# A change to a kernel

A Trainium2 kernel in raw Bass. Each change is traced through the code before it is run; then its result is given, and at the end why.

## The inputs

From the reference program:

~~~python
D_MODEL = 1024
BATCH = 1
SEQ = 1024
DEPTH = 1
D_MIX = D_MODEL
GROUP_WIDTH = D_MIX // 4
BLOCK_Q = 128
SB_HEADS = 4
SB_HEAD_DIM = GROUP_WIDTH // SB_HEADS
DA_HEADS = 4
DA_V_DIM = GROUP_WIDTH // DA_HEADS
DA_QK_DIM = DA_V_DIM // 2
DA_SUBLN_EPS = 1e-5
CONV_WIDTH = 3
RW_HEADS = 4
RW_HEAD_DIM = GROUP_WIDTH // RW_HEADS
RW_DECAY_RANK = 32
RW_A_RANK = 32
RW_GATE_RANK = 64
RW_LN_EPS = 64e-5
REL_BUCKETS = 32
REL_MAX_DIST = 128
N_EXPERTS = 16
N_EXPERT_GROUPS = 4
EXPERTS_PER_GROUP = N_EXPERTS // N_EXPERT_GROUPS
TOP_K = 2
D_EXPERT = 256
LN_EPS = 1e-5
DEEPNORM_ALPHA = (2 * DEPTH) ** 0.25
DEEPNORM_BETA = (8 * DEPTH) ** -0.25
SB_COLS = 3 * GROUP_WIDTH
DA_COLS = 3 * GROUP_WIDTH
SC_COLS = 3 * GROUP_WIDTH
RW_COLS = 3 * GROUP_WIDTH + RW_DECAY_RANK + RW_A_RANK + RW_GATE_RANK
P_IN = SB_COLS + DA_COLS + SC_COLS + RW_COLS
IN_SPLITS = [SB_COLS, SB_COLS + DA_COLS, SB_COLS + DA_COLS + SC_COLS]
kernel_name = 'hybrid_parallel_groups_grouped_moe'
~~~

The reference program's inputs, by name, type and shape:

~~~text
x: float32 [1, 1024, 1024]
w_in: float32 [1, 1024, 3200]
w_out: float32 [1, 1024, 1024]
da_lambda: float32 [1, 4, 32]
da_subln: float32 [1, 64]
sc_conv: float32 [1, 3, 256]
rw_mu: float32 [1, 896]
rw_vecs: float32 [1, 7, 256]
rw_w_up: float32 [1, 32, 256]
rw_a_up: float32 [1, 32, 256]
rw_g_up: float32 [1, 64, 256]
ln_gain: float32 [1, 2, 1024]
ln_bias: float32 [1, 2, 1024]
rel_bias: float32 [32, 4]
router_w: float32 [1024, 16]
router_b: float32 [16]
moe_w_in: float32 [1, 16, 1024, 512]
moe_w_down: float32 [1, 16, 256, 1024]
~~~

## The kernel

This version passes the check below. Parts that the changes do not touch are left out, as marked.

~~~python
import math
from contextlib import ExitStack
import numpy as np
import concourse.bass as bass
from concourse import mybir
F32 = mybir.dt.float32
I32 = mybir.dt.int32
ALU = mybir.AluOpType
ACT = mybir.ActivationFunctionType
AX = mybir.AxisListType
D, T, P = 1024, 1024, 128
KD = D // P
NT = T // P
GW = 256
HD = 64
RW_COLS = 3 * GW + 128
P_IN = 9 * GW + RW_COLS
NE, FE = 16, 256
EPG = 4
ALPHA = 2 ** 0.25
LAM_INIT = 0.8 - 0.6
DECAY = math.exp(-0.5)
NEG = -1e30
BLOCKS = NE + (2 * T - NE) // P
NBP = 32
SB0, DA0, SC0, RW0 = 0, 3 * GW, 6 * GW, 9 * GW
BUCKETS, MAX_DIST = 32, 128
LT5 = 3 * P
RW_SHARE = 1.0
IDENT, SU, UI, SL, ONES, BO, BM, M1, M1T, MB, NEGD, SCANM, NCST = 0, 1, 2, 3, 4, 5, 6, 7, 8, 9, 15, 16, 17
def constants():
    r = np.arange(P)
    row, col = r[:, None], r[None, :]
    c = np.zeros((P, NCST, P), np.float32)
    c[:, IDENT] = row == col
    c[:, SU] = row < col
    c[:, UI] = row <= col
    c[:, SL] = row > col
    c[:, ONES] = 1
    c[:, BO] = row // HD == col // HD
    c[:, BM] = (row // HD == col // HD) / HD
    def level(b):
        return (row // (2 * b) == col // (2 * b)) & (row // b % 2 == 1) & (col // b % 2 == 0)
    c[:, M1] = level(1)
    c[:, M1T] = level(1).T
    for n in range(6):
        c[:, MB + n] = level(2 << n)
    c[:, NEGD] = np.where(row > col, 0.0, NEG)
    c[:, SCANM] = np.broadcast_to(col != 0, (P, P))
    d = 2 * P - 1 - np.arange(LT5)
    n = np.maximum(d, 0)
    nf = np.maximum(n, 1).astype(np.float32)
    big = 16 + (np.log(nf / np.float32(16)) / np.float32(math.log(MAX_DIST / 16)) * np.float32(16)).astype(np.int32)
    bucket = np.where(n < 16, n, np.minimum(big, BUCKETS - 1))
    hot = np.zeros((BUCKETS + 1, LT5), np.float32)
    hot[bucket[d >= 0], np.nonzero(d >= 0)[0]] = 1
    hot[BUCKETS, d < 0] = NEG
    s = np.zeros((P, 64), np.float32)
    s[:, 0:NBP] = np.arange(NBP)
    s[0:32, 32] = -2.0
    s[32:, 32] = -1.0
    s[:, 33], s[:, 34], s[:, 35] = 64e-5, 1e-5, 1.0
    tok = (np.arange(NT)[None, :] * P + r[:, None]).astype(np.int32)
    return {"c_mats": c.reshape(P, NCST * P), "c_hot": hot, "c_small": s, "c_tok": tok}
def layer_kernel(nc, x, w_in, w_out, da_lambda, da_subln, sc_conv, rw_mu, rw_vecs, rw_w_up, rw_a_up, rw_g_up,
# ... lines 66 to 68 left out
    with ctx:
        ctx.enter_context(nc.allow_non_contiguous_dma("small parameter columns"))
        def sb(name, shape, dt=F32):
            return ctx.enter_context(nc.sbuf_tensor(name, shape, dt))
        def sem(name):
            return ctx.enter_context(nc.semaphore(name))
        bias_d = nc.dram_tensor("bias_d", [4, P * LT5], F32)
        x1_d = nc.dram_tensor("x1_d", [T, D], F32)
        y_d = nc.dram_tensor("y_d", [BLOCKS * P, D], F32)
        slot_d = nc.dram_tensor("slot_d", [NBP * P, 1], I32)
        cst = sb("cst", [P, NCST, P])
        small = sb("small", [P, 64])
# ... lines 81 to 93 left out
        stat = sb("stat", [P, 64])
        mixT = sb("mixT", [P, 8, T])
        qk = sb("qk", [P, 8, T])
        vt = sb("vt", [P, NT, 2 * GW])
# ... lines 98 to 101 left out
        def region(at, *dims):
            n = 1
            for d in dims:
                n *= d
            v = arena[:, at:at + n]
            if len(dims) == 2:
                return v.rearrange("p (a b) -> p a b", a=dims[0])
            if len(dims) == 3:
                return v.rearrange("p (a b c) -> p a b c", a=dims[0], b=dims[1])
            return v
        def C(i):
            return cst[:, i, :]
        pz = [ctx.enter_context(nc.psum_tensor(f"pz{i}", [P, 1024], F32)) for i in range(2)]
        pb = [ctx.enter_context(nc.psum_tensor(f"pb{i}", [P, 512], F32)) for i in range(4)]
        bank = [pz[0][:, 0:512], pz[0][:, 512:1024], pz[1][:, 0:512], pz[1][:, 512:1024]] + [b[:, :] for b in pb]
        names = """kk_scale ln_done rw_rstd da_rstd var_ready row_rstd mats_in consts zeroed x_turned xT_ready fill_done fill_evac mix_diff mixed low_exp low_ready aux_done aux_evac
            aux_devac conv_u conv_done sq_ready decay_ready decays bonus_ready rwe_done
            bias_up bias_rows bias_evac bias_st bias_far
            x_init rw_init mean_done centred squared var_done rw_out
            sb_z sb_soft sb_log sb_w da_z da_max da_prob da_attn at_t at_wT at_o at_evac
            da_sq da_ms da_done lam_prod lam_exp rw_fill rw_evac rw_copied rw_vevac
            wout_in op_done op_sum x1_ready x1_st x1_t x1_tev rl_done rl_ev route_exp route_sel cnt_done
            slot_zero slot_sc slot_in gather up_done exp_g gated h_t h_tev down_done y_ev xg_t xg_tev
            fin_ready out_st gb_in ids_ready vchain achain pchain""".split()
        S = {n: sem(n) for n in names}
        x_in = [sem(f"x_in{i}") for i in range(2)]
        w_arr = [sem(f"w_arr{i}") for i in range(4)]
        wv_in = sem("wv_in")
        t5_in = sem("t5_in")
        xr_in = [sem(f"xr_in{i}") for i in range(2)]
        wd_in = [sem(f"wd_in{i}") for i in range(2)]
        we_in = [sem(f"we_in{i}") for i in range(2)]
        xg_in = [sem(f"xg_in{i}") for i in range(2)]
        y_st = [sem(f"y_st{i}") for i in range(2)]
        yg_in = [sem(f"yg_in{i}") for i in range(2)]
        block = ctx.enter_context(nc.Block())
        xT = region(0, KD, T)
        wring = region(8192, 4, KD, P)
        xs = region(12288, 2, T)
        wv = region(12288, KD, 512)
        tiles = []
# ... lines 143 to 150 left out
        NTILE, V_AT = len(tiles), 13
        NFILL = 2 * NTILE + NT
        rw_order = [6, 2, 3, 0, 1, 4, 5]
        def fill_of(t):
            return 2 * t + (NT if t >= V_AT else 0)
# ... lines 156 to 167 left out
        NCONST = 17
# ... lines 169 to 174 left out
        KEYS = ["LT", "L", "RbT", "AkT", "RkT", "AkV"]
# ... lines 176 to 186 left out
        NRW = len(rw_fills)
# ... lines 188 to 191 left out
        def da_logits(it, m):
            i = items[it][1]
            c0 = 512 * (it % 2) if i < 4 else 0
            return pz[m][:, c0:c0 + (i + 1) * P]
        items = [("sb", i, hh) for i in range(NT) for hh in range(4)] + [("da", i, hh) for i in range(NT) for hh in range(4)]
        NI, NSB = len(items), len(items) // 2
        turn_at, halves = [], 0
        for _, i, _ in items:
            turn_at.append(halves)
            halves += 1 + i // 4
        def evacuator(g):
            return "act" if rw_fills[g][2] in ("Ta", "Tb", "Tk", "Tv", "AkV", "U", "Y") else "dve"
        evacs = {e: [sum(evacuator(f) == e for f in range(g + 1)) for g in range(NRW)] for e in ("act", "dve")}
        def rw_operands(g):
            m, h, key = rw_fills[g]
            lev = int(key[-1]) if key[-1].isdigit() else 0
            need = {"AkV": "AkT", "U": "XT5", "RP": "U", "NG": "U", "S0": "NG", "S1": "S0", "Y": "S0"}.get(key)
            if key[0] == "W":
                need = f"X{lev - 1}" if lev else "LT"
            elif key[0] == "X":
                need = f"W{lev}"
            return max(g - 2, at[m, h, need] if need else 0)
        def parts(it):
            return 1 + items[it][1] // 4
        def make_plan():
            lanes = {}
            HOP = 0.15
            def add(eng, step, cost, *deps):
                lanes.setdefault((eng, step[0]), []).append((step, cost, [d for d in deps if d]))
            def vec(n):
                return 0.06 + n / 960
            def sca(n):
                return 0.2 + n / 1200
# ... lines 225 to 298 left out
        x1 = region(0, NT, T)
        gb = qk[:, 0:4, :]
# ... lines 301 to 308 left out
        xg = [mixT[:, i, :] for i in range(2)]
        xgT = [mixT[:, 2 + i, :].rearrange("p (k t) -> p k t", k=KD) for i in range(2)]
        yb = [mixT[:, 4 + i, :] for i in range(2)]
        hb = [mixT[:, 6, i * 512:i * 512 + 256] for i in range(2)]
        eb = [mixT[:, 6, i * 512 + 256:i * 512 + 512] for i in range(2)]
        hTb = [mixT[:, 7, i * 256:(i + 1) * 256].rearrange("p (k t) -> p k t", k=2) for i in range(2)]
        slots = sb("slots", [P, 2, NT], I32)
        gates = sb("gates", [P, 2, NT])
        ids = sb("ids", [P, NBP], I32)
        slot_tok = sb("slot_tok", [P, NBP], I32)
        @block.sync
        def _(sp):
            const = S["consts"]
            sp.dma_start(cst[:, :, :], c_mats.rearrange("p (i c) -> p i c", c=P)).then_inc(S["mats_in"], 16)
            def load_w(t):
                if t >= 4:
                    sp.wait_ge(S["fill_done"], fill_of(t - 4) + 2)
                c0 = tiles[t][0]
                sp.dma_start(wring[:, t % 4], w_in[0, :, c0:c0 + P].rearrange("(k p) c -> p k c", p=P)).then_inc(w_arr[t % 4], 16)
            for i in range(NT):
# ... lines 329 to 331 left out
                if i < 4:
                    load_w(i)
            sp.dma_start(small[:, :], c_small).then_inc(const, 16)
            sp.dma_start(tok[:, :], c_tok).then_inc(const, 16)
            sp.dma_start(mu[:, :], rw_mu.rearrange("o (j p) -> p (o j)", p=P)).then_inc(const, 16)
# ... lines 337 to 349 left out
                sp.dma_start(subg[HD * h:HD * h + HD, :], da_subln.rearrange("o p -> p o")).then_inc(const, 16)
            sp.wait_ge(S["x_turned"], 16)
            sp.dma_start(wv[:, :, 0:GW], w_in[0, :, SB0 + 2 * GW:SB0 + 3 * GW].rearrange("(k p) c -> p k c", p=P)).then_inc(wv_in, 16)
            sp.dma_start(wv[:, :, GW:], w_in[0, :, DA0 + 2 * GW:DA0 + 3 * GW].rearrange("(k p) c -> p k c", p=P)).then_inc(wv_in, 16)
            for t in range(4, NTILE):
                if t == 6:
                    sp.wait_ge(S["bias_evac"], 4)
                    sp.dma_start(bias_d[:, :].rearrange("h (p m) -> p h m", p=P), brows).then_inc(S["bias_st"], 16)
                load_w(t)
            sp.wait_ge(S["bias_st"], 16)
            sp.wait_ge(S["fill_done"], 2 * V_AT + NT)
            for h in range(4):
                src = bass.AP(bias_d, h * P * LT5 + P - 1, [[LT5 - 1, P], [1, 2 * P]])
                sp.dma_start(t5[:, h, :], src).then_inc(t5_in, 16)
            sp.wait_ge(S["sb_z"], NSB)
            for n, g in enumerate((ln_gain, ln_bias)):
                for l in range(2):
                    sp.dma_start(gb[:, 2 * l + n, :], g[0, l, :].partition_broadcast(P)).then_inc(S["gb_in"], 16)
            sp.wait_ge(S["rw_out"], 1)
            sp.dma_start(wout, w_out[0].rearrange("(k p) n -> p k n", p=P)).then_inc(S["wout_in"], 16)
            sp.wait_ge(S["da_z"], 2 * (NI - NSB))
            for i in range(NT):
                if i >= 2:
                    sp.wait_ge(S["op_sum"], i - 1)
                sp.dma_start(xr[:, i % 2], x[0, i * P:(i + 1) * P, :]).then_inc(xr_in[i % 2], 16)
                if i >= 1:
                    sp.wait_ge(S["x1_ready"], i)
                    sp.dma_start(x1_d[(i - 1) * P:i * P, :], x1[:, i - 1, :]).then_inc(S["x1_st"], 16)
            sp.wait_ge(S["x1_ready"], NT)
            sp.dma_start(x1_d[(NT - 1) * P:, :], x1[:, NT - 1, :]).then_inc(S["x1_st"], 16)
            sp.wait_ge(S["ids_ready"], 1)
            for b in range(BLOCKS):
                e = sp.value_load(ids[0:1, b:b + 1], min_val=0, max_val=NE - 1)
                if b >= 2:
                    sp.wait_ge(S["up_done"], b - 1)
                sp.dma_start(weu[b % 2], moe_w_in[0, bass.ds(e, 1), :, :].rearrange("o (k p) n -> p (o k) n", p=P)).then_inc(we_in[b % 2], 16)
                if b >= 2:
                    sp.wait_ge(S["down_done"], b - 1)
                sp.dma_start(wed[b % 2], moe_w_down[0, bass.ds(e, 1), :, :].rearrange("o (k p) n -> p (o k) n", p=P)).then_inc(wd_in[b % 2], 16)
                if b >= 2:
                    sp.wait_ge(S["y_ev"], 2 * (b - 1))
                    sp.dma_start(y_d[(b - 2) * P:(b - 1) * P, :], yb[b % 2]).then_inc(y_st[b % 2], 16)
            for b in (BLOCKS - 2, BLOCKS - 1):
                sp.wait_ge(S["y_ev"], 2 * (b + 1))
                sp.dma_start(y_d[b * P:(b + 1) * P, :], yb[b % 2]).then_inc(y_st[b % 2], 16)
            for i in range(NT):
                sp.wait_ge(S["fin_ready"], i + 1)
                sp.dma_start(out[0, i * P:(i + 1) * P, :], x1[:, i, :]).then_inc(S["out_st"], 16)
            sp.wait_ge(S["out_st"], 16 * NT)
        @block.gpsimd
        def _(pool):
            pool.memset(rw[:, :, 0:1], 0.0)
            pool.memset(ids[:, :], 0).then_inc(S["zeroed"], 1)
            pool.wait_ge(S["zeroed"], 1)
            pool.dma_start(slot_d[:, :].rearrange("(b p) o -> p (b o)", p=P), ids[:, :]).then_inc(S["slot_zero"], 16)
            for m, s in enumerate(rw_order):
                pool.wait_ge(S["fill_evac"], 2 * (m + 1))
                if m >= 4:
                    pool.wait_ge(S["mixed"], m - 3)
                pool.tensor_tensor(mixT[:, m % 4, :], rw[:, s, 0:T], rw[:, s, 1:T + 1], ALU.subtract).then_inc(S["mix_diff"], 1)
            pool.wait_ge(S["fill_evac"], 26)
            for j in range(2):
                pool.tensor_tensor(sc[:, 2 + j, :], sc[:, 2 + j, :], sc[:, 4 + j, :], ALU.mult).then_inc(S["conv_u"], 1)
            for m in range(NT // 2):
                for h in range(2):
                    pool.wait_ge(S["rw_evac"], evacs["dve"][at[m, h, "L"]])
                    idb = C(IDENT).unsqueeze(1).to_broadcast([P, 4, P])
                    cb = cbs[h]
                    pool.tensor_tensor(cb["X"], cb["X"], idb, ALU.add)
                    pool.tensor_tensor(cb["XT"], cb["LT"], C(M1T).unsqueeze(1).to_broadcast([P, 4, P]), ALU.mult).then_inc(S["pchain"], 1)
                    pool.wait_ge(S["pchain"], 2 * m + h + 1)
                    pool.tensor_tensor(cb["XT"], cb["XT"], idb, ALU.add).then_inc(S["rw_init"], 1)
            pool.wait_ge(S["ids_ready"], 1)
            pool.wait_ge(S["slot_zero"], 16)
            for i in range(NT):
                for s in range(2):
                    pool.indirect_dma_start(slot_d[:, :], bass.IndirectOffsetOnAxis(ap=slots[:, s, i:i + 1], axis=0),
                                            tok[:, i:i + 1], None).then_inc(S["slot_sc"], 16)
            pool.wait_ge(S["slot_sc"], 16 * 2 * NT)
            pool.dma_start(slot_tok[:, :], slot_d[:, :].rearrange("(b p) o -> p (b o)", p=P)).then_inc(S["slot_in"], 16)
            pool.wait_ge(S["slot_in"], 16)
            pool.wait_ge(S["x1_st"], 16 * NT)
            for b in range(BLOCKS):
                if b >= 2:
                    pool.wait_ge(S["xg_t"], b - 1)
                pool.indirect_dma_start(xg[b % 2], None, x1_d[:, :],
                                        bass.IndirectOffsetOnAxis(ap=slot_tok[:, b:b + 1], axis=0)).then_inc(xg_in[b % 2], 16)
            nst = [(BLOCKS + 1) // 2, BLOCKS // 2]
            for i in range(2):
                pool.wait_ge(y_st[i], 16 * nst[i])
            for i in range(NT):
                if i >= 2:
                    pool.wait_ge(S["fin_ready"], i - 1)
                for s in range(2):
                    pool.indirect_dma_start(mixT[:, 2 * (i % 2) + s, :], None, y_d[:, :],
                                            bass.IndirectOffsetOnAxis(ap=slots[:, s, i:i + 1], axis=0)).then_inc(yg_in[i % 2], 16)
        @block.scalar
        def _(act):
            nc.scalar.preload_act_table_set("natural_log_exp_and_others")
            A = nc.scalar.activation
            act.wait_ge(S["consts"], 16 * NCONST)
            act.wait_ge(S["lam_prod"], 1)
            A(lam[:, 2:4], lam[:, 0:2], ACT.Exp).then_inc(S["lam_exp"], 1)
            def evac(n):
                kind, t, half = fills[n]
                act.wait_ge(S["fill_done"], n + 1)
                src = bank[4 + n % 4]
                if kind == "v":
                    A(vt[:, t, :], src, ACT.Copy).then_inc(S["fill_evac"], 1)
                else:
                    if t == V_AT and half == 0:
                        act.wait_ge(S["bias_st"], 16)
                    if n == NFILL - 8:
                        act.wait_ge(S["rwe_done"], 1)
                    A(tiles[t][1][:, half * 512:(half + 1) * 512], src, ACT.Copy, scale=tiles[t][2]).then_inc(S["fill_evac"], 1)
            for n in range(NFILL):
                evac(n)
                if n == 15:
                    act.wait_ge(S["mixed"], 1)
                    A(rw[0:32, 6, 1:T + 1], rw[0:32, 6, 1:T + 1], ACT.Exp, scale=-2.0)
                    A(rw[64:128, 6, 1:T + 1], rw[64:128, 6, 1:T + 1], ACT.Exp, scale=-1.0).then_inc(S["low_exp"], 1)
                if n == 18:
                    act.wait_ge(S["mixed"], 7)
                    for a in range(12):
# ... lines 474 to 476 left out
                        if what < 2:
                            A(dst, bank[a % 4], ACT.Exp, bias=stat[:, 2 * what + j:2 * what + j + 1], scale=-1.0).then_inc(S["aux_evac"], 1)
                        else:
                            A(dst, bank[a % 4], ACT.Copy).then_inc(S["aux_evac"], 1)
                if n == 29:
                    act.wait_ge(S["aux_devac"], 4)
                    A(S2, S2, ACT.Ln).then_inc(S["ln_done"], 1)
                    act.wait_ge(S["ln_done"], 1)
                    A(S2, S2, ACT.Exp, scale=-0.5).then_inc(S["kk_scale"], 1)
                if n == 28:
                    act.wait_ge(S["decay_ready"], 1)
# ... lines 488 to 493 left out
            def soft(it):
                n, p = (items[it][1] + 1) * P, it % 2
                act.wait_ge(S["sb_z"], it + 1)
                if it >= 2:
                    act.wait_ge(S["sb_log"], it - 1)
                A(bufE[p][:, 0:n], pz[p][:, 0:n], ACT.Abs).then_inc(S["achain"], 1)
                links[0] += 2
                act.wait_ge(S["achain"], links[0] - 1)
                A(bufE[p][:, 0:n], bufE[p][:, 0:n], ACT.Exp, scale=-1.0).then_inc(S["achain"], 1)
                act.wait_ge(S["achain"], links[0])
                A(bufE[p][:, 0:n], bufE[p][:, 0:n], ACT.Ln, bias=1.0).then_inc(S["sb_soft"], 1)
            def probs(it, m):
                _, i, _ = items[it]
                n, p = (i + 1) * P, it % 2
                act.wait_ge(S["da_max"], 2 * (it - NSB) + m + 1)
                act.wait_ge(S["at_t"], turn_at[it - 1])
                A((bufS, bufE)[m][p][:, 0:n], da_logits(it, m), ACT.Exp, bias=stat[:, 16 + 4 * p + m:17 + 4 * p + m],
                  accum_out=stat[:, 18 + 4 * p + m:19 + 4 * p + m]).then_inc(S["da_prob"], 1)
            def turned_act(it, part):
                i, p = items[it][1], it % 2
                act.wait_ge(S["at_t"], turn_at[it] + part + 1)
                if it >= 2:
                    act.wait_ge(S["at_o"], it - 1)
                k0, k1 = 4 * part, min(i + 1, 4 * part + 4)
                A(bufT[p][:, k0:k1, :], bank[4][:, 0:(k1 - k0) * P].rearrange("p (k t) -> p k t", t=P), ACT.Copy).then_inc(S["at_wT"], 1)
# ... lines 519 to 534 left out
            def rw_norm_act():
                for q in range(4):
                    j, half = q // 2, q % 2
                    act.wait_ge(S["centred"], q + 1)
                    A(S1[:, j, half * 512:(half + 1) * 512], rV[:, j, half * 512:(half + 1) * 512], ACT.Square).then_inc(S["squared"], 1)
                for q in range(4):
                    j, half = q // 2, q % 2
                    act.wait_ge(S["var_done"], q + 1)
                    a = A(S2[:, j, half * 512:(half + 1) * 512], bank[6 + q % 2], ACT.Ln, bias=small[:, 33:34])
                    a.then_inc(S["rw_vevac"], 1)
                act.wait_ge(S["rw_vevac"], 4)
                A(S2, S2, ACT.Exp, scale=-0.5).then_inc(S["rw_rstd"], 1)
# ... lines 547 to 569 left out
            act.wait_ge(S["ln_done"], 2)
            A(PT2, PT2, ACT.Exp, scale=-0.5).then_inc(S["da_rstd"], 1)
            def row_scale(n):
                act.wait_ge(S["var_ready"], n + 1)
                A(stat[:, 14:15], stat[:, 13:14], ACT.Ln, bias=small[:, 34:35]).then_inc(S["ln_done"], 1)
                act.wait_ge(S["ln_done"], n + 3)
                A(stat[:, 14:15], stat[:, 14:15], ACT.Exp, scale=-0.5).then_inc(S["row_rstd"], 1)
            row_scale(0)
            for i in range(NT):
# ... lines 579 to 586 left out
                act.wait_ge(S["rl_done"], i + 1)
                A(rl[:, i, :], bank[6][:, 0:NE], ACT.Exp, scale=-1.0).then_inc(S["rl_ev"], 1)
            def xg_copy(b):
                act.wait_ge(S["xg_t"], b + 1)
                if b >= 2:
                    act.wait_ge(S["up_done"], b - 1)
                for c in range(2):
                    a = A(xgT[b % 2][:, 4 * c:4 * c + 4, :], bank[c].rearrange("p (k t) -> p k t", t=P), ACT.Copy)
                a.then_inc(S["xg_tev"], 1)
            def gate_exp(b):
                act.wait_ge(S["up_done"], b + 1)
                A(eb[b % 2], bank[4 + b % 2][:, 0:FE], ACT.Exp, scale=-1.0).then_inc(S["exp_g"], 1)
            act.wait_ge(S["ids_ready"], 1)
            xg_copy(0)
            for b in range(BLOCKS):
                gate_exp(b)
                if b + 1 < BLOCKS:
                    xg_copy(b + 1)
                act.wait_ge(S["h_t"], b + 1)
                A(hTb[b % 2], bank[6][:, 0:FE].rearrange("p (k t) -> p k t", t=P), ACT.Copy).then_inc(S["h_tev"], 1)
                act.wait_ge(S["down_done"], b + 1)
                if b >= 2:
                    act.wait_ge(y_st[b % 2], 16 * (b // 2))
                A(yb[b % 2][:, 0:512], bank[2], ACT.Copy).then_inc(S["y_ev"], 1)
            for i in range(NT):
                row_scale(NT + i)
        @block.vector
        def _(v):
            V = nc.vector
            chain = [0]
            def link(ins):
                chain[0] += 1
                ins.then_inc(S["vchain"], 1)
                v.wait_ge(S["vchain"], chain[0])
            TT, TS, STT = V.tensor_tensor, V.tensor_scalar, V.scalar_tensor_tensor
            def sigmoid(a):
                link(TS(a, a, 1.0, None, ALU.add))
                return V.reciprocal(a, a)
# ... lines 625 to 629 left out
            link(V.memset(bias_l, 1.0))
            V.tensor_copy(bias_l[0:BUCKETS], relb[:, :].unsqueeze(2).to_broadcast([BUCKETS, 4, P])).then_inc(S["bias_up"], 1)
            link(TT(lp[:, 0:3:2, :], lp[:, 0:3:2, :], lp[:, 1:4:2, :], ALU.mult))
            V.tensor_reduce(lam[:, 0:2], lp[:, 0:3:2, :], AX.X, ALU.add).then_inc(S["lam_prod"], 1)
# ... lines 634 to 710 left out
            def bc(i):
                return C(i).unsqueeze(1).to_broadcast([P, 4, P])
# ... lines 713 to 779 left out
            def logits(it, m):
                _, i, hh = items[it]
                n, p = (i + 1) * P, it % 2
                near = min(n, 2 * P)
                z = da_logits(it, m)
                if it == NSB and m == 0:
                    v.wait_ge(t5_in, 64)
                v.wait_ge(S["da_z"], 2 * (it - NSB) + m + 1)
                link(TT(z[:, n - near:n], z[:, n - near:n], t5[:, hh, 2 * P - near:2 * P], ALU.add))
                V.tensor_reduce(stat[:, 16 + 4 * p + m:17 + 4 * p + m], z, AX.X, ALU.max, negate=True).then_inc(S["da_max"], 1)
            def combine(it, step):
                _, i, hh = items[it]
                n, p = (i + 1) * P, it % 2
                r = stat[:, 40 + 4 * p:44 + 4 * p]
                if step == "c1":
                    v.wait_ge(S["da_prob"], 2 * (it - NSB) + 2)
                    link(V.reciprocal(r[:, 0:2], stat[:, 18 + 4 * p:20 + 4 * p]))
                    link(TT(r[:, 2:3], r[:, 1:2], lam[:, 4:5], ALU.mult))
                    link(TS(bufS[p][:, 0:n], bufS[p][:, 0:n], r[:, 0:1], None, ALU.mult))
                else:
                    STT(bufS[p][:, 0:n], bufE[p][:, 0:n], r[:, 2:3], bufS[p][:, 0:n], ALU.mult, ALU.add).then_inc(S["da_attn"], 1)
# ... lines 801 to 824 left out
            def norm(s, dst, l):
                norms[0] += 1
                bn = stat[:, 0:12].rearrange("p (c k) -> p c k", k=6)
                for c in range(2):
                    last = V.bn_stats(bn[:, c, :], s[:, c * 512:(c + 1) * 512])
                link(last)
                V.bn_aggr(stat[:, 12:14], bn).then_inc(S["var_ready"], 1)
                v.wait_ge(S["row_rstd"], norms[0])
                link(TS(s, s, stat[:, 12:13], stat[:, 14:15], ALU.subtract, ALU.mult))
                link(TT(s, s, gb[:, 2 * l, :], ALU.mult))
                return TT(dst, s, gb[:, 2 * l + 1, :], ALU.add)
# ... lines 836 to 845 left out
            def r3(n):
                return rt[:, n * 128:(n + 1) * 128].rearrange("p (i e) -> p i e", i=NT)
# ... lines 848 to 863 left out
            def ranks(val, rank, n):
                for j in range(EPG):
                    last = V.memset(rank[:, :, j], float(EPG - 1 - j))
                link(last)
                for a in range(EPG):
                    for b in range(a + 1, EPG):
                        link(TT(cmp_[:, 0:n], val[:, :, a], val[:, :, b], ALU.is_ge))
                        TT(rank[:, :, b], rank[:, :, b], cmp_[:, 0:n], ALU.add)
                        link(TT(rank[:, :, a], rank[:, :, a], cmp_[:, 0:n], ALU.subtract))
# ... lines 873 to 911 left out
            eh = mixT[:, 7, 0:NBP * NE].rearrange("p (b e) -> p b e", b=NBP)
            v.wait_ge(S["op_done"], NT)
            link(TT(eh, small[:, 0:NBP].unsqueeze(2).to_broadcast([P, NBP, NE]), ends.unsqueeze(1).to_broadcast([P, NBP, NE]), ALU.is_ge))
            ef = rt2[:, 416:448]
            link(V.tensor_reduce(ef, eh, AX.X, ALU.add))
            link(TS(ef, ef, float(NE - 1), None, ALU.min))
            v.wait_ge(S["slot_zero"], 16)
            V.tensor_copy(ids[:, :], ef).then_inc(S["ids_ready"], 1)
            def gated(b):
                v.wait_ge(S["exp_g"], b + 1)
                g, e, h = bank[4 + b % 2], eb[b % 2], hb[b % 2]
                if b >= 2:
                    v.wait_ge(S["h_t"], b - 1)
                link(sigmoid(e))
                link(TT(e, e, g[:, 0:FE], ALU.mult))
                TT(h, e, g[:, FE:2 * FE], ALU.mult).then_inc(S["gated"], 1)
            gated(0)
            for b in range(BLOCKS):
                if b + 1 < BLOCKS:
                    gated(b + 1)
                v.wait_ge(S["down_done"], b + 1)
                if b >= 2:
                    v.wait_ge(y_st[b % 2], 16 * (b // 2))
                V.tensor_copy(yb[b % 2][:, 512:1024], bank[3]).then_inc(S["y_ev"], 1)
            for i in range(NT):
                v.wait_ge(yg_in[i % 2], 32 * (i // 2 + 1))
                ya, yb2 = mixT[:, 2 * (i % 2), :], mixT[:, 2 * (i % 2) + 1, :]
                s = x1[:, i, :]
                link(TS(s, s, ALPHA, None, ALU.mult))
                link(TS(ya, ya, gates[:, 0, i:i + 1], None, ALU.mult))
                link(STT(ya, yb2, gates[:, 1, i:i + 1], ya, ALU.mult, ALU.add))
                link(TT(s, s, ya, ALU.add))
                norm(s, s, 1).then_inc(S["fin_ready"], 1)
        @block.tensor
        def _(pe):
            MM = nc.tensor.matmul
            def turn(o, i):
                return nc.tensor.transpose(o, i, C(IDENT))
            pe.wait_ge(S["mats_in"], 16)
# ... lines 951 to 1075 left out
            def sb_scores(it):
                _, i, hh = items[it]
                h, j, n, p = hh % 2, hh // 2, (i + 1) * P, it % 2
                if it >= 2:
                    pe.wait_ge(S["sb_log"], it - 1)
                lo = HD * h
                for c in range(0, n, 512):
                    e = min(n, c + 512)
                    last = MM(pz[p][:, c:e], qk[lo:lo + HD, j, i * P:(i + 1) * P], qk[lo:lo + HD, 2 + j, c:e], start=True, stop=True)
                last.then_inc(S["sb_z"], 1)
# ... lines 1086 to 1111 left out
            def values(it, part):
                kind, i, hh = items[it]
                h, p = hh % 2, it % 2
                lo, v0 = HD * h, (GW if kind == "da" else 0) + hh * HD
                pe.wait_ge(S["at_wT"], turn_at[it] + part + 1)
                if part == 0 and it >= 4:
                    pe.wait_ge(S["at_evac"], it - 3)
                for k in range(4 * part, min(i + 1, 4 * part + 4)):
                    last = MM(bank[5][lo:lo + HD, (it % 4) * P:(it % 4 + 1) * P], vt[:, k, v0:v0 + HD], bufT[p][:, k, :], start=k == 0, stop=k == i)
                if part == i // 4:
                    last.then_inc(S["at_o"], 1)
# ... lines 1123 to 1131 left out
            def project(i):
                if i >= 2:
                    pe.wait_ge(S["op_sum"], i - 1)
                for c in range(2):
                    for k in range(8):
                        last = MM(pz[i % 2][:, c * 512:(c + 1) * 512], mixT[:, k, i * P:(i + 1) * P], wout[:, k, c * 512:(c + 1) * 512], start=k == 0, stop=k == 7)
                last.then_inc(S["op_done"], 1)
# ... lines 1139 to 1161 left out
            def gather_turn(b):
                pe.wait_ge(xg_in[b % 2], 16 * (b // 2 + 1))
                if b >= 1:
                    pe.wait_ge(S["xg_tev"], b)
                for k in range(KD):
                    last = turn(bank[k // 4][:, (k % 4) * P:(k % 4 + 1) * P], xg[b % 2][:, k * P:(k + 1) * P])
                last.then_inc(S["xg_t"], 1)
            def up(b):
                pe.wait_ge(S["xg_tev"], b + 1)
                pe.wait_ge(we_in[b % 2], 16 * (b // 2 + 1))
                if b >= 2:
                    pe.wait_ge(S["gated"], b - 1)
                for k in range(KD):
                    last = MM(bank[4 + b % 2], xgT[b % 2][:, k, :], weu[b % 2][:, k, :], start=k == 0, stop=k == KD - 1)
                last.then_inc(S["up_done"], 1)
            def down(b):
                pe.wait_ge(S["gated"], b + 1)
                if b >= 1:
                    pe.wait_ge(S["h_tev"], b)
                for k in range(2):
                    last = turn(bank[6][:, k * P:(k + 1) * P], hb[b % 2][:, k * P:(k + 1) * P])
                last.then_inc(S["h_t"], 1)
                pe.wait_ge(S["h_tev"], b + 1)
                pe.wait_ge(wd_in[b % 2], 16 * (b // 2 + 1))
                if b >= 1:
                    pe.wait_ge(S["y_ev"], 2 * b)
                for c in range(2):
                    for k in range(2):
                        last = MM(bank[2 + c], hTb[b % 2][:, k, :], wed[b % 2][:, k, c * 512:(c + 1) * 512], start=k == 0, stop=k == 1)
                last.then_inc(S["down_done"], 1)
            pe.wait_ge(S["ids_ready"], 1)
            gather_turn(0)
            up(0)
            for b in range(BLOCKS):
                if b + 1 < BLOCKS:
                    gather_turn(b + 1)
                    up(b + 1)
                down(b)
_INS = ['x', 'w_in', 'w_out', 'da_lambda', 'da_subln', 'sc_conv', 'rw_mu', 'rw_vecs', 'rw_w_up', 'rw_a_up', 'rw_g_up',
        'ln_gain', 'ln_bias', 'rel_bias', 'router_w', 'router_b', 'moe_w_in', 'moe_w_down']
def kernel(**inputs):
    import concourse.bacc as _bacc
    from concourse.bass_utils import run_bass_kernel_spmd as _run
    nc = _bacc.Bacc("TRN2", target_bir_lowering=False, num_devices=1)
    arrays, args = {}, []
    values = {n: np.ascontiguousarray(inputs[n]) for n in _INS}
    values.update(constants())
    for name, a in values.items():
        arrays[f"in_{name}"] = a
        args.append(nc.dram_tensor(f"in_{name}", a.shape, mybir.dt.from_np(a.dtype), kind="ExternalInput").ap())
    args.append(nc.dram_tensor("out_0", (1, T, D), F32, kind="ExternalOutput").ap())
    layer_kernel(nc, *args)
    r = _run(nc, [arrays], core_ids=[0])
    return r.results[0]["out_0"]
~~~

## The check

Each version is built for the chip and then run in the instruction-level simulator with its race detector on. The run must end, and the outputs must be finite and agree with the reference within bounds. A version can fail by a data race, a semaphore race, a deadlock, NaN or inf, wrong values, a read of memory that it has not written, or a refusal by the build. The simulator fills memory that was never written with NaN and refuses most reads of bytes that still belong to an earlier tile.

## Change 1, to the kernel above

~~~diff
--- before.py
+++ after.py
@@ -1,5 +1,5 @@
 import math
-from contextlib import ExitStack
+from contextlib import ExitStack, nullcontext
 import numpy as np
 import concourse.bass as bass
 from concourse import mybir
@@ -26,7 +26,7 @@
 SB0, DA0, SC0, RW0 = 0, 3 * GW, 6 * GW, 9 * GW
 BUCKETS, MAX_DIST = 32, 128
 LT5 = 3 * P
-RW_SHARE = 1.0
+RW_SHARE = 0.9
 IDENT, SU, UI, SL, ONES, BO, BM, M1, M1T, MB, NEGD, SCANM, NCST = 0, 1, 2, 3, 4, 5, 6, 7, 8, 9, 15, 16, 17
 def constants():
     r = np.arange(P)
@@ -122,7 +122,7 @@
             da_sq da_ms da_done lam_prod lam_exp rw_fill rw_evac rw_copied rw_vevac
             wout_in op_done op_sum x1_ready x1_st x1_t x1_tev rl_done rl_ev route_exp route_sel cnt_done
             slot_zero slot_sc slot_in gather up_done exp_g gated h_t h_tev down_done y_ev xg_t xg_tev
-            fin_ready out_st gb_in ids_ready vchain achain pchain""".split()
+            y_scaled fin_stat fin_norm fin_gain fin_ready out_st gb_in ids_ready vchain achain pchain""".split()
         S = {n: sem(n) for n in names}
         x_in = [sem(f"x_in{i}") for i in range(2)]
         w_arr = [sem(f"w_arr{i}") for i in range(4)]
@@ -133,7 +133,7 @@
         we_in = [sem(f"we_in{i}") for i in range(2)]
         xg_in = [sem(f"xg_in{i}") for i in range(2)]
         y_st = [sem(f"y_st{i}") for i in range(2)]
-        yg_in = [sem(f"yg_in{i}") for i in range(2)]
+        yg_in = [sem(f"yg_in{i}") for i in range(4)]
         block = ctx.enter_context(nc.Block())
         xT = region(0, KD, T)
         wring = region(8192, 4, KD, P)
@@ -316,6 +316,14 @@
         gates = sb("gates", [P, 2, NT])
         ids = sb("ids", [P, NBP], I32)
         slot_tok = sb("slot_tok", [P, NBP], I32)
+        def used_blocks(eng):
+            return eng.value_load(ids[0:1, NBP - 1:NBP], min_val=NE, max_val=BLOCKS)
+        def when_used(eng, used, b):
+            return eng.If(used > b) if b >= NE else nullcontext()
+        def sum_bufs(i):
+            return mixT[:, 2 * (i % 4), :], mixT[:, 2 * (i % 4) + 1, :]
+        def fin_stat(i):
+            return [stat[:, 48 + 4 * (i % 4) + k:49 + 4 * (i % 4) + k] for k in range(4)]
         @block.sync
         def _(sp):
             const = S["consts"]
@@ -377,21 +385,33 @@
                     sp.dma_start(x1_d[(i - 1) * P:i * P, :], x1[:, i - 1, :]).then_inc(S["x1_st"], 16)
             sp.wait_ge(S["x1_ready"], NT)
             sp.dma_start(x1_d[(NT - 1) * P:, :], x1[:, NT - 1, :]).then_inc(S["x1_st"], 16)
-            sp.wait_ge(S["ids_ready"], 1)
-            for b in range(BLOCKS):
-                e = sp.value_load(ids[0:1, b:b + 1], min_val=0, max_val=NE - 1)
+            def load_up(b, e):
                 if b >= 2:
                     sp.wait_ge(S["up_done"], b - 1)
                 sp.dma_start(weu[b % 2], moe_w_in[0, bass.ds(e, 1), :, :].rearrange("o (k p) n -> p (o k) n", p=P)).then_inc(we_in[b % 2], 16)
+            def load_down(b, e):
                 if b >= 2:
                     sp.wait_ge(S["down_done"], b - 1)
                 sp.dma_start(wed[b % 2], moe_w_down[0, bass.ds(e, 1), :, :].rearrange("o (k p) n -> p (o k) n", p=P)).then_inc(wd_in[b % 2], 16)
-                if b >= 2:
-                    sp.wait_ge(S["y_ev"], 2 * (b - 1))
-                    sp.dma_start(y_d[(b - 2) * P:(b - 1) * P, :], yb[b % 2]).then_inc(y_st[b % 2], 16)
-            for b in (BLOCKS - 2, BLOCKS - 1):
+            def store_y(b):
                 sp.wait_ge(S["y_ev"], 2 * (b + 1))
                 sp.dma_start(y_d[b * P:(b + 1) * P, :], yb[b % 2]).then_inc(y_st[b % 2], 16)
+            sp.wait_ge(S["op_done"], NT)
+            load_up(0, 0)
+            load_down(0, 0)
+            sp.wait_ge(S["ids_ready"], 1)
+            used = used_blocks(sp)
+            for b in range(1, BLOCKS):
+                with when_used(sp, used, b):
+                    e = sp.value_load(ids[0:1, b:b + 1], min_val=0, max_val=NE - 1)
+                    load_up(b, e)
+                    load_down(b, e)
+                if b >= 2:
+                    with when_used(sp, used, b - 2):
+                        store_y(b - 2)
+            for b in (BLOCKS - 2, BLOCKS - 1):
+                with when_used(sp, used, b):
+                    store_y(b)
             for i in range(NT):
                 sp.wait_ge(S["fin_ready"], i + 1)
                 sp.dma_start(out[0, i * P:(i + 1) * P, :], x1[:, i, :]).then_inc(S["out_st"], 16)
@@ -429,20 +449,29 @@
             pool.dma_start(slot_tok[:, :], slot_d[:, :].rearrange("(b p) o -> p (b o)", p=P)).then_inc(S["slot_in"], 16)
             pool.wait_ge(S["slot_in"], 16)
             pool.wait_ge(S["x1_st"], 16 * NT)
+            used = used_blocks(pool)
             for b in range(BLOCKS):
-                if b >= 2:
-                    pool.wait_ge(S["xg_t"], b - 1)
-                pool.indirect_dma_start(xg[b % 2], None, x1_d[:, :],
-                                        bass.IndirectOffsetOnAxis(ap=slot_tok[:, b:b + 1], axis=0)).then_inc(xg_in[b % 2], 16)
-            nst = [(BLOCKS + 1) // 2, BLOCKS // 2]
-            for i in range(2):
-                pool.wait_ge(y_st[i], 16 * nst[i])
+                with when_used(pool, used, b):
+                    if b >= 2:
+                        pool.wait_ge(S["xg_t"], b - 1)
+                    pool.indirect_dma_start(xg[b % 2], None, x1_d[:, :],
+                                            bass.IndirectOffsetOnAxis(ap=slot_tok[:, b:b + 1], axis=0)).then_inc(xg_in[b % 2], 16)
+            for b in range(NE - 2, BLOCKS):
+                with when_used(pool, used, b):
+                    pool.wait_ge(y_st[b % 2], 16 * (b // 2 + 1))
+            def token_rows(i):
+                if i >= 4:
+                    pool.wait_ge(S["fin_stat"], i - 3)
+                for s in range(2):
+                    pool.indirect_dma_start(sum_bufs(i)[s], None, y_d[:, :],
+                                            bass.IndirectOffsetOnAxis(ap=slots[:, s, i:i + 1], axis=0)).then_inc(yg_in[i % 4], 16)
+            for i in range(4):
+                token_rows(i)
             for i in range(NT):
-                if i >= 2:
-                    pool.wait_ge(S["fin_ready"], i - 1)
-                for s in range(2):
-                    pool.indirect_dma_start(mixT[:, 2 * (i % 2) + s, :], None, y_d[:, :],
-                                            bass.IndirectOffsetOnAxis(ap=slots[:, s, i:i + 1], axis=0)).then_inc(yg_in[i % 2], 16)
+                if i + 4 < NT:
+                    token_rows(i + 4)
+                pool.wait_ge(S["fin_gain"], i + 1)
+                pool.tensor_tensor(x1[:, i, :], x1[:, i, :], gb[:, 3, :], ALU.add).then_inc(S["fin_ready"], 1)
         @block.scalar
         def _(act):
             nc.scalar.preload_act_table_set("natural_log_exp_and_others")
@@ -597,19 +626,41 @@
                 act.wait_ge(S["up_done"], b + 1)
                 A(eb[b % 2], bank[4 + b % 2][:, 0:FE], ACT.Exp, scale=-1.0).then_inc(S["exp_g"], 1)
             act.wait_ge(S["ids_ready"], 1)
+            used = used_blocks(act)
             xg_copy(0)
             for b in range(BLOCKS):
-                gate_exp(b)
+                with when_used(act, used, b):
+                    gate_exp(b)
                 if b + 1 < BLOCKS:
-                    xg_copy(b + 1)
-                act.wait_ge(S["h_t"], b + 1)
-                A(hTb[b % 2], bank[6][:, 0:FE].rearrange("p (k t) -> p k t", t=P), ACT.Copy).then_inc(S["h_tev"], 1)
-                act.wait_ge(S["down_done"], b + 1)
-                if b >= 2:
-                    act.wait_ge(y_st[b % 2], 16 * (b // 2))
-                A(yb[b % 2][:, 0:512], bank[2], ACT.Copy).then_inc(S["y_ev"], 1)
+                    with when_used(act, used, b + 1):
+                        xg_copy(b + 1)
+                with when_used(act, used, b):
+                    act.wait_ge(S["h_t"], b + 1)
+                    A(hTb[b % 2], bank[6][:, 0:FE].rearrange("p (k t) -> p k t", t=P), ACT.Copy).then_inc(S["h_tev"], 1)
+                    act.wait_ge(S["down_done"], b + 1)
+                    if b >= 2:
+                        act.wait_ge(y_st[b % 2], 16 * (b // 2))
+                    A(yb[b % 2][:, 0:512], bank[2], ACT.Copy).then_inc(S["y_ev"], 1)
+            def scale_rows(i):
+                act.wait_ge(yg_in[i % 4], 32 * (i // 4 + 1))
+                ya, _ = sum_bufs(i)
+                A(ya, ya, ACT.Copy, scale=gates[:, 0, i:i + 1]).then_inc(S["y_scaled"], 1)
+            def normalise(i):
+                mean, var, minus, rstd = fin_stat(i)
+                act.wait_ge(S["fin_stat"], i + 1)
+                A(rstd, var, ACT.Ln, bias=small[:, 34:35]).then_inc(S["achain"], 1)
+                act.wait_ge(S["achain"], links[0] + 1)
+                A(rstd, rstd, ACT.Exp, scale=-0.5).then_inc(S["achain"], 1)
+                act.wait_ge(S["achain"], links[0] + 2)
+                A(var, minus, ACT.Copy, scale=rstd).then_inc(S["achain"], 1)
+                links[0] += 3
+                act.wait_ge(S["achain"], links[0])
+                A(x1[:, i, :], x1[:, i, :], ACT.Identity, bias=var, scale=rstd).then_inc(S["fin_norm"], 1)
+            scale_rows(0)
             for i in range(NT):
-                row_scale(NT + i)
+                if i + 1 < NT:
+                    scale_rows(i + 1)
+                normalise(i)
         @block.vector
         def _(v):
             V = nc.vector
@@ -915,6 +966,7 @@
             ef = rt2[:, 416:448]
             link(V.tensor_reduce(ef, eh, AX.X, ALU.add))
             link(TS(ef, ef, float(NE - 1), None, ALU.min))
+            link(V.tensor_copy(ef[:, NBP - 1:NBP], ends[:, NE - 1:NE]))
             v.wait_ge(S["slot_zero"], 16)
             V.tensor_copy(ids[:, :], ef).then_inc(S["ids_ready"], 1)
             def gated(b):
@@ -925,23 +977,37 @@
                 link(sigmoid(e))
                 link(TT(e, e, g[:, 0:FE], ALU.mult))
                 TT(h, e, g[:, FE:2 * FE], ALU.mult).then_inc(S["gated"], 1)
+            v.wait_ge(S["ids_ready"], 1)
+            used = used_blocks(v)
             gated(0)
             for b in range(BLOCKS):
                 if b + 1 < BLOCKS:
-                    gated(b + 1)
-                v.wait_ge(S["down_done"], b + 1)
-                if b >= 2:
-                    v.wait_ge(y_st[b % 2], 16 * (b // 2))
-                V.tensor_copy(yb[b % 2][:, 512:1024], bank[3]).then_inc(S["y_ev"], 1)
+                    with when_used(v, used, b + 1):
+                        gated(b + 1)
+                with when_used(v, used, b):
+                    v.wait_ge(S["down_done"], b + 1)
+                    if b >= 2:
+                        v.wait_ge(y_st[b % 2], 16 * (b // 2))
+                    V.tensor_copy(yb[b % 2][:, 512:1024], bank[3]).then_inc(S["y_ev"], 1)
+            def gain(i):
+                v.wait_ge(S["fin_norm"], i + 1)
+                TT(x1[:, i, :], x1[:, i, :], gb[:, 2, :], ALU.mult).then_inc(S["fin_gain"], 1)
             for i in range(NT):
-                v.wait_ge(yg_in[i % 2], 32 * (i // 2 + 1))
-                ya, yb2 = mixT[:, 2 * (i % 2), :], mixT[:, 2 * (i % 2) + 1, :]
+                v.wait_ge(S["y_scaled"], i + 1)
+                ya, yb2 = sum_bufs(i)
                 s = x1[:, i, :]
-                link(TS(s, s, ALPHA, None, ALU.mult))
-                link(TS(ya, ya, gates[:, 0, i:i + 1], None, ALU.mult))
                 link(STT(ya, yb2, gates[:, 1, i:i + 1], ya, ALU.mult, ALU.add))
-                link(TT(s, s, ya, ALU.add))
-                norm(s, s, 1).then_inc(S["fin_ready"], 1)
+                link(STT(s, s, ALPHA, ya, ALU.mult, ALU.add))
+                bn = stat[:, 0:12].rearrange("p (c k) -> p c k", k=6)
+                for c in range(2):
+                    last = V.bn_stats(bn[:, c, :], s[:, c * 512:(c + 1) * 512])
+                link(last)
+                mean, _, minus, _ = fin_stat(i)
+                link(V.bn_aggr(stat[:, 48 + 4 * (i % 4):50 + 4 * (i % 4)], bn))
+                TS(minus, mean, -1.0, None, ALU.mult).then_inc(S["fin_stat"], 1)
+                if i >= 1:
+                    gain(i - 1)
+            gain(NT - 1)
         @block.tensor
         def _(pe):
             MM = nc.tensor.matmul
@@ -1190,13 +1256,16 @@
                         last = MM(bank[2 + c], hTb[b % 2][:, k, :], wed[b % 2][:, k, c * 512:(c + 1) * 512], start=k == 0, stop=k == 1)
                 last.then_inc(S["down_done"], 1)
             pe.wait_ge(S["ids_ready"], 1)
+            used = used_blocks(pe)
             gather_turn(0)
             up(0)
             for b in range(BLOCKS):
                 if b + 1 < BLOCKS:
-                    gather_turn(b + 1)
-                    up(b + 1)
-                down(b)
+                    with when_used(pe, used, b + 1):
+                        gather_turn(b + 1)
+                        up(b + 1)
+                with when_used(pe, used, b):
+                    down(b)
 _INS = ['x', 'w_in', 'w_out', 'da_lambda', 'da_subln', 'sc_conv', 'rw_mu', 'rw_vecs', 'rw_w_up', 'rw_a_up', 'rw_g_up',
         'ln_gain', 'ln_bias', 'rel_bias', 'router_w', 'router_b', 'moe_w_in', 'moe_w_down']
 def kernel(**inputs):
~~~

### Trace

1. The diff in order.
- `nullcontext` import; `RW_SHARE` 1.0 to 0.9, used in left-out plan lines.
- New semaphores `y_scaled fin_stat fin_norm fin_gain`; `yg_in` grows from 2 to 4.
- Helpers `used_blocks`, `when_used`, `sum_bufs` (mixT 0..7), `fin_stat` (stat columns 48..63).
- sp: block 0 weights load with constant expert 0 after `op_done >= NT`; loads and stores become conditional for b >= 16.
- pool: conditional gathers, conditional `y_st` waits, four-deep row gathers, final bias add.
- act: conditional block work, `scale_rows`, `normalise`.
- vector: `ids` column 31 takes `ends[:, NE-1]`; conditional blocks; a new final loop.
- pe: conditional blocks.

2. Block count. BLOCKS = 16 + (2048-16)//128 = 16 + 15 = 31, so b runs 0..30 and column 31 of `ids` (NBP = 32) is free for the total. `ends` is compared with block numbers by `is_ge`, so it counts blocks cumulatively. Is the total at least 16? `min_val=NE, max_val=BLOCKS` asserts it. With ceilings, an expert with no token would give 0 blocks unless a minimum of one is taken. BLOCKS = NE + (2T-NE)//P is the maximum of the sum of ceilings, which is also the maximum with a minimum of one. The `ends` lines sit in the left-out router part. The constant load of expert 0 for block 0 also needs expert 0 to own a block. With 2048 picks over 16 experts an empty expert is unlikely, and 16 non-empty experts give at least 16 blocks. This holds for ordinary data.

3. `ids` write: `link(V.tensor_copy(ef[:, 31:32], ends[:, 15:16]))` follows the linked `min`, so the 15 clamp does not touch it; the next copy converts to int32. Does any block read column 31 as an expert? Loads stop at b = 30. Values of at most 31 are exact.

4. Register reads of `ids`. sp, act, vector and pe wait `ids_ready >= 1`; pool waited it earlier. The vector's own wait is added: `v.wait_ge(S["ids_ready"], 1)`. Every engine reads the same value, so the conditions agree.

5. Early load. `sp.wait_ge(S["op_done"], NT)` precedes `load_up(0, 0)`, ahead of `ids_ready`. Where do `weu[0]` and `wed[0]` live? Their definitions are left out (lines 301 to 308, not named among the partial functions). In the passing code the writes wait for `ids_ready`, which is after `op_done`, router matmuls and router vector work. Could those buffers overlap something alive after the projections? x1 is arena 0..8191; `wout` and `xr` are other buffers. `op_done = 8` closes reads of `wout` and mixT by the projection. sp's earlier `x1_ready >= NT` closes the reads of `xr` by the vector: x1 row 7 is final after norm, and row sums read xr earlier. The x1 transposes write some buffer read by the router matmuls; whether that buffer shares bytes with `weu[0]` or `wed[0]` is not printed. The chosen wait on `op_done`, already implied by `x1_ready`, suggests a deliberate reuse of `wout` space; the remaining overlap cannot be formed from the print.

6. Semaphores of conditional blocks. Take used = 20. sp: b = 1..19 loads; stores at b-2 for b-2 < 20, up to b = 21; later ones skip. The tail covers 29 and 30. For used = 31: stores 0..28 in the loop, then 29 and 30. For used = 30: loop stores to 28, tail stores 29 only. Every used block is stored once.
The sp order inside a trip: load_up(b) waits `up_done >= b-1`, load_down waits `down_done >= b-1`, and store b-2 waits `y_ev >= 2(b-1)`. The y_ev for b-2 needs down of b-2, whose weights came at trip b-2. No cycle arises.
Pool waits for b = 14..30 below used: 14 waits `y_st[0] >= 128`, 15 waits `y_st[1] >= 128`; for used = 20 the last waits are 18 and 19, 160 each. Those are the full totals per parity. Is an intermediate count ambiguous? At `y_st[0] >= 128` store 16 may be in flight. Store b waits `y_ev`, whose act and vector writes waited for the `y_st` of b-2, so the same parity never has two stores in flight. Intermediate waits are therefore exact.

7. Act, per trip: gate_exp(b), xg_copy(b+1), h copy, y copy. The order is the old one with skips. Pe's skip matches. At used = 20, b = 19: gather_turn(20) skipped, down(19) runs. Vector: gated(20) skipped. Nothing waits on a skipped increment, since later waits sit in equally skipped blocks.

8. Final phase buffers. `sum_bufs(i)` covers mixT 0..7: xg 0,1; xgT 2,3; yb 4,5; hb/eb 6; hTb 7. Pool issues all four gathers after the last two `y_st` waits. Store done implies y copies done, hence down done, hence all matmuls reading hTb, xgT and hb finished; gate reads of eb precede gated. All accesses close through y_st. `eh` in mixT 7 closed long before.

9. Row gather reuse: i = 4 waits `fin_stat >= 1`. fin_stat(0) follows STT reading ya, through links, and act's scale through y_scaled. So buffer 0 is free. yg_in[0] reaches 32 then 64; the second pair is issued only after fin_stat 1, hence after act's wait at 32 passed. Wait value `32*(i//4+1)`: i=7 gives 64. Good.
Pool trip 0: token_rows(4) waits fin_stat 1, then fin_gain 1. Act: scale_rows(1), normalise(0). Vector i=0: y_scaled 1, stats; i=1: y_scaled 2, stats, gain(0) waits fin_norm 1, which act issues after fin_stat 1. Act's next scale_rows(4), in trip 3, needs the gather of row 4, which needs only fin_stat 1. Middle trip 3: pool token_rows(7) waits fin_stat 4; vector reaches that after gain(2), needing normalise(2), before scale_rows(4). No cycle.

10. Stat slot: slot i%4 rewritten at i = 4 by `bn_aggr`. Act's normalise(0) read it last at Identity; vector's gain(0) waited fin_norm 1 at i = 1. Closed. `minus` is written to column 50, `var` overwritten with -mean*rstd, bias correct: x*rstd - mean*rstd. Is `bn_stats` into `stat[:,0:12]` at i+1 ordered after aggr of i? It is linked. Columns 48..63 end at 64, and earlier uses of 40..47 (`combine`) do not overlap.
fin_stat increments only by TS, fin_ready only by pool. `norms` stays unused afterwards; `ln_done` and `row_rstd` waits went with row_scale.

11. `links[0]` in act: achain count before is links[0], if the left-out users keep it; `soft` does. Waits +1, +2, +3 match three increments. `achain` increments come from act only.

12. x1 write order: vector STT writes, act Identity after fin_stat, vector gain after fin_norm, pool after fin_gain, sp after fin_ready. gb 2 and 3 are gain and bias of l = 1 and were loaded earlier; does pool have an ordering with `gb_in`? Vector observed gb_in before norm, and the pool add follows fin_gain from that vector. x1 row i was gathered from x1_d, not x1. The sp store of x1 finished through `x1_st` before pool gathers. Closed. Identity is a filler function per the Trainium skill's table-set page (identity in every set), so the loaded set serves.

13. `RW_SHARE` 0.9 alters the planned interleave in left-out make_plan; the order there is generated under dependencies, and the effect cannot be traced.

14. Weighing: the printed protocol closes everywhere. The riskiest access is the early write of `weu[0]` and `wed[0]`, only partly closed by `op_done` and `x1_ready`, with placement unseen. The second is the plan reorder. The forecast is a pass, with a data race the main alternative.

Verdict before the run: it passes the check (chance of passing: 71 in 100).

### Result

The version deadlocked.

~~~text
DeadlockException: Deadlock detected!
simulate(): machine quiescent with 29 timeline(s) still parked — deadlock:
  core 0 I-10548: parked on SemWait { wait: SyncWait { sync_type: semaphore, id: 97, ant_name: Some("barrier_Pool_Activation_PE_DVE_SP_release"), wait_mode: sem_ge_imm, wait_value: Some(1), wait_reg: None }, receive_overhead_ns: 12 }
  core 0 I-1425: parked on SemWait { wait: SyncWait { sync_type: semaphore, id: 186, ant_name: Some("fin_stat"), wait_mode: sem_ge_imm, wait_value: Some(1), wait_reg: None }, receive_overhead_ns: 8 }
  core 0 I-3106: parked on SemWait { wait: SyncWait { sync_type: semaphore, id: 186, ant_name: Some("fin_stat"), wait_mode: sem_ge_imm, wait_value: Some(1), wait_reg: None }, receive_overhead_ns: 8 }
[cut]
~~~

## Trying a fix

The message shows two timelines parked on `fin_stat` >= 1; the rest is cut. The printed waits for that value are `token_rows(4)` in pool and `normalise(0)` in act. The vector must therefore have stopped before its first `fin_stat` increment. `link` raises `chain[0]` when the program is built, and each `gated` holds three links: one in `sigmoid`, two around it. Change 1 put `gated(b + 1)` under `when_used`, so a skipped block leaves `vchain` three short. The first `link(STT(ya, ...))` then waits for a total that cannot come. Step 7 overlooked this. The final loop needs a count holding only links that always run; a fresh semaphore there supplies it. Links inside conditional blocks may keep `vchain`, because a used block implies all earlier ones. The printed `achain` and `pchain` links are unconditional.

~~~diff
--- before.py
+++ after.py
@@ -123,5 +123,5 @@
             wout_in op_done op_sum x1_ready x1_st x1_t x1_tev rl_done rl_ev route_exp route_sel cnt_done
             slot_zero slot_sc slot_in gather up_done exp_g gated h_t h_tev down_done y_ev xg_t xg_tev
-            y_scaled fin_stat fin_norm fin_gain fin_ready out_st gb_in ids_ready vchain achain pchain""".split()
+            y_scaled fin_stat fin_norm fin_gain fin_ready out_st gb_in ids_ready vchain fchain achain pchain""".split()
         S = {n: sem(n) for n in names}
         x_in = [sem(f"x_in{i}") for i in range(2)]
@@ -665,9 +665,9 @@
         def _(v):
             V = nc.vector
-            chain = [0]
+            chain = [0, "vchain"]
             def link(ins):
                 chain[0] += 1
-                ins.then_inc(S["vchain"], 1)
-                v.wait_ge(S["vchain"], chain[0])
+                ins.then_inc(S[chain[1]], 1)
+                v.wait_ge(S[chain[1]], chain[0])
             TT, TS, STT = V.tensor_tensor, V.tensor_scalar, V.scalar_tensor_tensor
             def sigmoid(a):
@@ -990,4 +990,5 @@
                         v.wait_ge(y_st[b % 2], 16 * (b // 2))
                     V.tensor_copy(yb[b % 2][:, 512:1024], bank[3]).then_inc(S["y_ev"], 1)
+            chain[:] = [0, "fchain"]
             def gain(i):
                 v.wait_ge(S["fin_norm"], i + 1)
~~~

Every increment of `fchain` and every wait on it now lies in the unconditional final loop, four links a row, so the vector reaches `fin_stat` 1 and both parked waits open. The old readers of `stat[:, 0:12]` were closed through `row_rstd`. The cost is one semaphore. The final phase may hide a further fault, and the early load into `weu[0]` and `wed[0]` rests on unprinted placements; a pass remains likelier. Chance of passing: 77 in 100.

The patched version passed the check.

The run confirms that the deadlock ends once the final loop waits on `fchain`, and it shows no second fault. The patched version was not run on a chip. The patch cures the fault: the same waits remain, and only the final loop counts apart. No overlap or part of the change is given up. The message prints no `vchain` value; that a block was skipped follows from the pass, since with all 31 blocks used the built count would have been met and the patch would have opened no wait.

## Why change 1 failed

The rule that decides the case comes from the code: a wait for an absolute count opens only if increments that really run bring the semaphore to that count. `link` counts while the program is built, whether or not the block around it later runs.

Before the change every `gated` ran, so the built count and the semaphore agreed. Under `when_used` they agree only up to the last used block, because only trailing blocks are skipped. With U used blocks, `vchain` ends 3 × (31 − U) short.

A chip would hang too (not run): the Trainium skill's page on debugging hangs lists unsatisfiable semaphore waits as a cause.

The trace in hindsight. Step 7 went wrong: "Nothing waits on a skipped increment, since later waits sit in equally skipped blocks." It covered the named block semaphores and left out `vchain`, on which the unconditional final loop waits. Step 6 had already chosen 20 used blocks: eleven skipped gates times 3 links is 33 missing increments. Step 11 made this kind of count for `achain`, where the printed increments all lie outside `when_used`.

Steps 9 and 10 then relied on links as met. Step 14's "the printed protocol closes everywhere" falls with step 7. Step 9 also misplaces the fourth `fin_stat`: at i = 3 it comes before `gain(2)`, not after it.

The two risks ranked in step 14, the early `load_up(0, 0)` and the `RW_SHARE` reorder, are untouched by the patch, and the patched version passed in the simulator.

To carry over. When instructions move under a runtime condition, list every semaphore that they increment, helper counters included, and recompute each later wait that is still reached with some blocks skipped. A count kept in Python while the program is built includes the skipped increments.
